# A change to a kernel

A Trainium2 kernel in raw Bass. Each change is traced through the code before it is run; then its result is given, and at the end why.

## The inputs

From the reference program:

~~~python
D_MODEL = 1024
BATCH = 1
SEQ = 1024
DEPTH = 1
DEC_BATCH = 8
DEC_SEQ = 4
PAST_LEN = 2048
PAGE_SIZE = 128
D_MIX = D_MODEL
D_A = D_MIX // 2
N_BLK_A = 8
BLK_W_A = D_A // N_BLK_A
CONV_W = 4
RG_C = 8.0
D_B = D_MIX - D_A
HEAD_DIM = 64
N_HEADS_B = D_B // HEAD_DIM
DILATED_CFG = ((128, 1), (512, 4), (2048, 16))
WIN_MAX = max(w for w, _ in DILATED_CFG)
Q_BLK = 128
ROPE_THETA = 10000.0
N_GROUPS = 4
N_EXP_PER_GROUP = 4
N_EXPERTS = N_GROUPS * N_EXP_PER_GROUP
TOP_K_INNER = 2
D_EXPERT = 512
DN_ALPHA = (2.0 * DEPTH) ** 0.25
DN_BETA = (8.0 * DEPTH) ** -0.25
LN_EPS = 1e-5
NEG_INF = -1e30
kernel_name = "hymba_rglru_dilated_hmoe_step"
F32 = jnp.float32
~~~

The reference program's inputs, by name, type and shape:

~~~text
x_prompt: float32 [1, 1024, 1024]
x_sample: float32 [8, 4, 1024]
state_conv: float32 [8, 3, 512]
state_rglru: float32 [8, 512]
cache_win_k: float32 [8, 2048, 8, 64]
cache_win_v: float32 [8, 2048, 8, 64]
c_prompt: float32 [1, 1024]
c_sample: float32 [8, 1024]
w_ada: float32 [1024, 6144]
b_ada: float32 [6144]
w_in: float32 [1024, 2560]
conv_w: float32 [4, 512]
conv_b: float32 [512]
w_rg_a: float32 [8, 64, 64]
b_rg_a: float32 [8, 64]
w_rg_x: float32 [8, 64, 64]
b_rg_x: float32 [8, 64]
rg_lambda: float32 [512]
g_norm_a: float32 [512]
g_norm_b: float32 [512]
w_out: float32 [1024, 1024]
ln1_g: float32 [1024]
ln1_b: float32 [1024]
w_router_group: float32 [1024, 4]
b_router_group: float32 [4]
w_router_expert: float32 [4, 1024, 4]
b_router_expert: float32 [4, 4]
w_exp_gate: float32 [16, 1024, 512]
w_exp_up: float32 [16, 1024, 512]
w_exp_down: float32 [16, 512, 1024]
ln2_g: float32 [1024]
ln2_b: float32 [1024]
~~~

## The kernel

This version passes the check below. Parts that the changes do not touch are left out, as marked.

~~~python
import math
from contextlib import ExitStack
import numpy as np
import concourse.bass as bass
from concourse import mybir
F32 = mybir.dt.float32
F32R = mybir.dt.float32r
I32 = mybir.dt.int32
ALU = mybir.AluOpType
ACT = mybir.ActivationFunctionType
X = mybir.AxisListType.X
P = 128
D = 1024
KD = D // P
SEQ = 1024
NT = SEQ // P
# ... lines 17 to 19 left out
TOK = SEQ + NS
DA = 512
CT = DA // P
DB = 512
H = 8
HD = 64
PAIRS = H // 2
PAST = 2048
NMOD = 6
NSEQ = 1 + B
# ... lines 30 to 46 left out
ROUTE_PARTS = (("valid", TOK // P + 1), ("before", P), ("restart", NE * (TOK // P + 1)), ("steps", NT),
# ... lines 48 to 51 left out
SKEYS = NEAR + TS * FARM + NS
def aligned(offset):
    return (offset + 31) // 32 * 32
def ds(a, n):
    return bass.ds(a, n)
class Sem:
    def __init__(self, sem, unit=1, credit=0):
        self.sem, self.unit, self.credit = sem, unit, credit
    def at(self, events):
        value = (events + self.credit) * self.unit
        assert not isinstance(value, int) or value > 0, "no wait is needed here"
        return value
# ... lines 64 to 82 left out
def block_semaphores(nc, ctx):
    taken = []
    def new(name):
        taken.append(nc.alloc_semaphore(name))
# ... lines 87 to 92 left out
def program(nc, a, out, dram):
    ctx = ExitStack()
    with ctx:
        def alloc(c):
            return lambda name, shape, dt=F32: c.enter_context(nc.sbuf_tensor(name, shape, dt))
        sb = alloc(ctx)
        ident = sb("ident", [P, P])
        cols = sb("cols", [P, 40])
        silu = sb("silu", [P, KD, NSEQ])
        s_ring0 = [Sem(nc.alloc_semaphore(f"ring{j}"), 16) for j in range(10)]
        s_wo = [Sem(nc.alloc_semaphore(f"wo{j}"), 16) for j in range(4)]
# ... lines 104 to 109 stand in the diff
        with ExitStack() as late:
            sbl = alloc(late)
            at_a = aligned(nc.sbuf_base)
            gelu_in = sbl("gelu_in", [P, CT, TOK])
            ssq = sbl("ssq", [P, NT + 1, CT])
            with ExitStack() as c2:
                sb2 = alloc(c2)
                at_q = aligned(nc.sbuf_base)
                qT = sb2("qT", [P, PAIRS, TOK])
# ... lines 119 to 125 stand in the diff
                ybT = sb2("ybT", [P, PAIRS, TOK])
                at_r = aligned(nc.sbuf_base)
                ring0 = {"at": at_r, "slots": sb2("ring0", [P, 4, 4, DB]),
# ... lines 129 to 135 stand in the diff
                mixing(nc, a, out, dram, ident, cols, gelu_in, ybT, ssq, logits, at_v, split, ring0, s_wo, s_rows, s_fill)
        with ExitStack() as c4:
            sb4 = alloc(c4)
            route = {
                "w": sb4("w12", [P, 2, NT + 1]),
# ... lines 141 to 149 left out
            with ExitStack() as c5:
                sb5 = alloc(c5)
                new_sem = block_semaphores(nc, c5)
                ew = {
                    "gu": sb5("e_wgu", [P, 2, KD, FE]),
                    "down": sb5("e_wd", [P, KF, D]),
                    "s_gate": Sem(new_sem("e_wgate"), 16),
                    "s_up": Sem(new_sem("e_wup"), 16),
                    "s_d": Sem(new_sem("e_wdn"), 16),
                }
                raw = [aligned(nc.sbuf_base) - 4 * KD * FE * i for i in (3, 2, 1)]
                late_x = [nc.alloc_sbuf_tensor_at(f"x1_late{t}", [P, D], F32, offset=raw[t // 4] + 4 * D * (t % 4)) for t in range(NT + 1)]
                late_dg = nc.alloc_sbuf_tensor_at("w_diagonal", [P, 2, NT + 1, P], F32, offset=raw[2] + 4 * D)
# ... lines 163 to 169 stand in the diff
    PIECE = 4 * P * KD
    NSR = B * (CONVW - 1) + B
    NTAIL = B * TS + (CONVW - 1) + 1 + B
    TAIL_S, TAIL_P, TAIL_HP, TAIL_HS = 0, NS, NS + 3, NS + 4
    NTT = NT + 1
    COPIES = (2, 3, 4, 5, 7, 8, 10, 11)
    LAST = 4
    HALF = MW // 2
# ... lines 178 to 180 left out
    BLOCKS = ["X0", "G0", "X1", "G1", "X2", "G2", "X3", "G3"]
    SECTIONS = (2, 1, 0)
    NPIECE = len(BLOCKS) + 4 * len(SECTIONS)
    event = {name: e for e, name in enumerate(EVENTS)}
    with ExitStack() as ctx:
        new_sem = block_semaphores(nc, ctx)
        sb = lambda n, s, dt=F32: ctx.enter_context(nc.sbuf_tensor(n, s, dt))
        ps = lambda n, s: ctx.enter_context(nc.psum_tensor(n, s, F32))
        place = lambda n, s, offset: nc.alloc_sbuf_tensor_at(n, s, F32, offset=offset)
        S = lambda n, unit=1: Sem(new_sem(n), unit)
        at_u = aligned(nc.sbuf_base)
# ... lines 192 to 197 stand in the diff
        at_wa = aligned(nc.sbuf_base)
        wa = sb("wa", [P, CT, P])
        wx = sb("wx", [P, CT, P])
        strow = sb("st_rows", [NTAIL, DA])
        xs = sb("xs", [P, CT, B, CONVW - 1 + TS])
# ... lines 203 to 206 left out
        modS = sb("modS", [P, 2, KD, NSEQ])
        cos = sb("n_cos", [P, NTT, HD // 2])
        sin = sb("n_sin", [P, NTT, HD])
        rot = sb("n_rot", [P, ROT, DB])
        tmp = place("n_tmp", [P, 2, DB], at_wa)
# ... lines 212 to 217 stand in the diff
        cs = place("cs", [NSEQ, D], at_wl + 4 * PIECE)
        cT = place("cT", [P, KD, QROWS], at_wl + 5 * PIECE)
        bias = place("m_bias", [P, 2, HALF], at_wl + 5 * PIECE + 1024)
        rows = place("rows", [40, P], at_wl + 5 * PIECE + 3072)
        mod = place("mod", [P, 2, HALF], at_wl + 3 * PIECE)
        slot = lambda i: at_q + 4 * TOK * i
        xc = [place(f"xc{p}", [P, TOK], slot(p)) for p in range(2)]
        tr, ti, av, tl, hh = (place(n, [P, TOK], slot(2 + i)) for i, n in enumerate(("tr", "ti", "av", "tl", "hh")))
        xa = [place(f"xa{p}", [P, CONVW - 1 + TOK], at_v + 4256 * p) for p in range(2)]
        gg = [place("gg0", [P, TOK], at_v + 2 * 4256), place("gg1", [P, TOK], slot(7))]
        sq = place("sq", [P, TOK], at_v + 2 * 4256 + 4 * TOK)
        sq3 = place("sq3", [P, TOK], slot(2))
# ... lines 230 to 293 left out
        def piece_done(n):
            if n < len(BLOCKS):
                return s_pe, event[BLOCKS[n]] + 1
            section, i = divmod(n - len(BLOCKS), 4)
            return (s_q, NTT * (section + 1)) if i == 3 else (s_pp, 3 * section + i + 1)
        @block.sync
        def _(sp):
# ... lines 301 to 314 left out
            def load_piece(n):
                if n >= RAW:
                    sp.wait_ge(s_wl.sem, s_wl.at(n - RAW + 1))
                if n < len(BLOCKS):
                    c, g = int(BLOCKS[n][1]), BLOCKS[n][0] == "G"
                    src = w_in[:, :, g * DA + c * P:g * DA + (c + 1) * P]
                else:
                    section, i = divmod(n - len(BLOCKS), 4)
# ... lines 323 to 326 left out
            def copy_cache(n):
                b, (src, dst) = n % B, ((kc, ko), (vc, vo))[n // B]
                sp.dma_start(dst[b:b + 1, 0:PAST - TS, :], src[b:b + 1, TS:PAST, :]).then_inc(s_cache.sem, s_cache.unit)
            sp.dma_start(crow[0:1, :], a["c_prompt"]).then_inc(s_c.sem, s_c.unit)
            sp.dma_start(crow[1:NSEQ, :], a["c_sample"]).then_inc(s_c.sem, s_c.unit)
            sp.dma_start(ident[:, :], a["k_ident"]).then_inc(s_c.sem, s_c.unit)
# ... lines 333 to 342 left out
            for j in range(QUAD):
                x, b = divmod(j, 2)
                src = b_ada[:, x * D:(x + 1) * D].rearrange("o (h b m) -> o h b m", h=2, b=2)[:, :, b, :]
                sp.dma_start(bias[QROWS * j:QROWS * j + NSEQ, :, :], src.to_broadcast([NSEQ, 2, HALF])).then_inc(s_bias.sem, s_bias.unit)
# ... lines 347 to 378 left out
                load_piece(n)
                if n in COPIES:
                    copy_cache(copied)
                    copied += 1
            sp.wait_ge(s_qt.sem, s_qt.at(NTT))
# ... lines 384 to 389 stand in the diff
            nc.gpsimd.memset(cT[:, :, :], 0.0).then_inc(s_z.sem, s_z.unit)
            nc.gpsimd.memset(bias[:, :, :], 0.0).then_inc(s_z.sem, s_z.unit)
            nc.gpsimd.memset(wa[:, :, :], 0.0).then_inc(s_z.sem, s_z.unit)
            nc.gpsimd.memset(wx[:, :, :], 0.0).then_inc(s_z.sem, s_z.unit)
            nc.gpsimd.memset(one[:, :], 1.0).then_inc(s_z.sem, s_z.unit)
# ... lines 395 to 398 left out
        def _(pe):
            def turn_x(t):
# ... lines 401 to 405 left out
                for k in range(KD):
                    last = nc.tensor.transpose(psA[:, 2 * (t % 3) + k // 4, (k % 4) * P:(k % 4) * P + n], xt[t % 4][0:n, k * P:(k + 1) * P], ident[0:n, 0:n])
# ... lines 408 to 416 left out
            def turn_mod(h):
# ... lines 418 to 420 left out
                for i in range(2):
                    last = nc.tensor.transpose(psX[:, i * P:(i + 1) * P], mod[:, h, i * P:(i + 1) * P], ident[:, :])
                last.then_inc(s_mt.sem, s_mt.unit)
            def constants_rows():
# ... lines 425 to 427 left out
                nc.tensor.transpose(psX[:, 0:40], rows[:, :], ident[0:40, 0:40])
                for c in range(CT):
                    last = nc.tensor.transpose(psX[:, 64 + c * NSR:64 + (c + 1) * NSR], strow[0:NSR, c * P:(c + 1) * P], ident[0:NSR, 0:NSR])
# ... lines 431 to 439 left out
            def branch(name):
                n, e = BLOCKS.index(name), event[name]
# ... lines 442 to 485 left out
            def turn_tail():
                pe.wait_ge(s_tl.sem, s_tl.at(CT))
                for c in range(CT):
                    last = nc.tensor.transpose(psX[0:NTAIL, c * P:(c + 1) * P], tail[:, c, :], ident[:, :])
                last.then_inc(s_tt.sem, s_tt.unit)
            def product(n):
# ... lines 492 to 499 left out
                for k in range(KD):
                    m = len(BLOCKS) + 4 * section + k // 2
# ... lines 502 to 513 left out
            def turn_qk(m):
# ... lines 515 to 521 left out
                for p in range(PAIRS):
                    last = nc.tensor.transpose(bank[:, p * P:p * P + n], rot[0:n, m % ROT, p * P:(p + 1) * P], ident[0:n, 0:n])
# ... lines 524 to 526 left out
            for k in range(KD):
                last = nc.tensor.transpose(psX[:, k * NSEQ:(k + 1) * NSEQ], cs[:, k * P:(k + 1) * P], ident[0:NSEQ, 0:NSEQ])
# ... lines 529 to 578 left out
        def _(act):
            kp, vp = (out[n].rearrange("o s h d -> (o s) (h d)") for n in ("k_p", "v_p"))
            def upper(n):
                act.wait_ge(s_wr[n % RAW].sem, s_wr[n % RAW].at(n // RAW + 1))
                if n >= RING:
                    s, value = piece_done(n - RING)
                    act.wait_ge(s.sem, s.at(value))
# ... lines 586 to 590 left out
            def scaled(k):
                nc.scalar.activation(xT[:, k, 0:SEQ], xT[:, k, 0:SEQ], ACT.Identity, scale=modS[:, 1, k, 0:1], bias=modS[:, 0, k, 0:1]).then_inc(s_u.sem, s_u.unit)
# ... lines 593 to 608 left out
            def evict_g(c):
# ... lines 610 to 614 left out
                nc.scalar.copy(wide(ga[:, c, :]), chunk(e)).then_inc(s_ae.sem, s_ae.unit)
# ... lines 616 to 618 left out
            def gate_out(name, dst, b):
                c, e = int(name[1]), event[name]
                act.wait_ge(s_pe.sem, s_pe.at(e + 1))
                nc.scalar.activation(wide(dst[:, :]), chunk(e), ACT.Tanh, scale=0.5, bias=sm[:, b, c:c + 1]).then_inc(s_ae.sem, s_ae.unit)
            def decays(c):
                act.wait_ge(s_ae.sem, s_ae.at(event[f"r{c}"] + 1))
                nc.scalar.activation(tl[:, :], tr[:, :], ACT.Tanh, scale=sm[:, 5, c:c + 1], bias=sm[:, 5, c:c + 1]).then_inc(s_ga.sem, s_ga.unit)
                nc.scalar.activation(av[:, :], tr[:, :], ACT.Exp, scale=sm[:, 4, c:c + 1], bias=sm[:, 4, c:c + 1]).then_inc(s_ga.sem, s_ga.unit)
# ... lines 627 to 639 left out
            def ends(c):
# ... lines 641 to 645 left out
                nc.scalar.activation((sq if c < CT - 1 else sq3)[:, :], ga[:, c, :], ACT.Square).then_inc(s_sq.sem, s_sq.unit)
                nc.scalar.copy(tail[:, c, TAIL_HP:TAIL_HP + 1], hh[:, SEQ - 1:SEQ]).then_inc(s_hp.sem, s_hp.unit)
                nc.scalar.copy(tail[:, c, TAIL_HS:], hh[:, SEQ:TOK].rearrange("p (b t) -> p b t", t=TS)[:, :, TS - 1]).then_inc(s_tl.sem, s_tl.unit)
            def evict_v(t):
# ... lines 650 to 657 left out
                nc.scalar.copy(v_all[0:n, t, :], psA[0:n, t % 6, :]).then_inc(s_va.sem, s_va.unit)
                act.wait_ge(s_va.sem, s_va.at(t + 1))
                act.dma_start(vp[t * P:(t + 1) * P, :] if t < NT else dram["v_new"], v_all[0:n, t, :]).then_inc(s_vo.sem, s_vo.unit)
            def turned_qk(m):
# ... lines 662 to 667 left out
                nc.scalar.copy((kT if m < NTT else qT)[:, :, t * P:t * P + n], bank[:, :].rearrange("p (k m) -> p k m", k=PAIRS)[:, :, 0:n]).then_inc(s_qe.sem, s_qe.unit)
                if m < NTT:
                    act.dma_start(kp[t * P:(t + 1) * P, :] if t < NT else dram["k_new"], rot[0:n, m % ROT, :]).then_inc(s_ko[m % ROT].sem, s_ko[m % ROT].unit)
# ... lines 671 to 686 left out
            nc.scalar.activation(sm[:, 0, :], cols[:, LM:LM + CT], ACT.Abs).then_inc(s_sm.sem, s_sm.unit)
# ... lines 688 to 690 left out
            nc.scalar.activation(sm[:, 2, :], sm[:, 1, :], ACT.Ln, bias=1.0).then_inc(s_sm.sem, s_sm.unit)
# ... lines 692 to 745 left out
        def _(v):
# ... lines 747 to 757 left out
            def constant_columns():
                v.wait_ge(s_pr.sem, s_pr.at(1))
                nc.vector.tensor_copy(cols[:, :], psX[:, 0:40]).then_inc(s_co.sem, s_co.unit)
# ... lines 761 to 764 left out
            def decay_constants():
                v.wait_ge(s_co.sem, s_co.at(1))
                v.wait_ge(s_sm.sem, s_sm.at(3))
                st.link(nc.vector.tensor_scalar(sm[:, 3, :], cols[:, LM:LM + CT], -1.0, 0.0, ALU.mult, ALU.max))
# ... lines 769 to 771 left out
                st.after(nc.vector.tensor_scalar(sm[:, 6, :], cols[:, BA:BA + CT], 0.5, None, ALU.mult))
                st.link(nc.vector.tensor_scalar(sm[:, 7, :], cols[:, BX:BX + CT], 0.5, None, ALU.mult))
                nc.vector.tensor_copy(sm[:, 8, :], sm[:, 7, :]).then_inc(s_sm.sem, s_sm.unit)
            def convolution(c):
                x, src = xc[c % 2], xa[c % 2]
                xq = x[:, SEQ:TOK].rearrange("p (b t) -> p b t", t=TS)
# ... lines 778 to 780 left out
                st.link(nc.vector.tensor_copy(xs[:, c, :, CONVW - 1:], src[:, CONVW - 1 + SEQ:].rearrange("p (b t) -> p b t", t=TS)))
                st.after(nc.vector.tensor_copy(tail[:, c, 0:NS].rearrange("p (b t) -> p b t", t=TS), xs[:, c, :, CONVW - 1:]))
                st.after(nc.vector.tensor_copy(tail[:, c, TAIL_P:TAIL_P + 3], src[:, SEQ:SEQ + 3]))
                for j in range(CONVW):
                    wj = cols[:, CV + 4 * j + c:CV + 4 * j + c + 1]
                    sp_, sq_ = src[:, j:j + SEQ], xs[:, c, :, j:j + TS]
                    if j == 0:
                        cb = cols[:, CB + c:CB + c + 1]
                        st.after(nc.vector.tensor_scalar(x[:, 0:SEQ], sp_, wj, cb, ALU.mult, ALU.add))
                        st.link(nc.vector.tensor_scalar(xq, sq_, wj, cb, ALU.mult, ALU.add))
                    elif j < CONVW - 1:
                        st.after(nc.vector.scalar_tensor_tensor(out=x[:, 0:SEQ], in0=sp_, scalar=wj, in1=x[:, 0:SEQ], op0=ALU.mult, op1=ALU.add))
                        st.link(nc.vector.scalar_tensor_tensor(out=xq, in0=sq_, scalar=wj, in1=xq, op0=ALU.mult, op1=ALU.add))
                    else:
                        st.link(nc.vector.scalar_tensor_tensor(out=x[:, 0:SEQ], in0=sp_, scalar=wj, in1=x[:, 0:SEQ], op0=ALU.mult, op1=ALU.add))
                        nc.vector.scalar_tensor_tensor(out=xq, in0=sq_, scalar=wj, in1=xq, op0=ALU.mult, op1=ALU.add).then_inc(s_xc.sem, s_xc.unit)
            def gelu_argument(c):
# ... lines 798 to 800 left out
                nc.vector.scalar_tensor_tensor(out=g, in0=g, scalar=1.0 / 0.044715, in1=ga[:, c, :], op0=ALU.add, op1=ALU.mult).then_inc(s_t2.sem, s_t2.unit)
# ... lines 802 to 804 left out
            def scan(c):
                x, g = xc[c % 2], ga[:, c, :]
# ... lines 807 to 815 left out
                st.after(nc.vector.tensor_tensor_scan(hh[:, 0:SEQ], av[:, 0:SEQ], ti[:, 0:SEQ], 0.0, ALU.mult, ALU.add))
                hq, aq, uq = (z[:, SEQ:TOK].rearrange("p (b t) -> p b t", t=TS) for z in (hh, av, ti))
# ... lines 818 to 853 left out
            nc.vector.tensor_copy(silu[:, :, :], cT[:, :, 0:NSEQ]).then_inc(s_cT.sem, s_cT.unit)
# ... lines 855 to 859 left out
            for h in range(2):
                v.wait_ge(s_mm.sem, s_mm.at(KD * (h + 1)))
                nc.vector.tensor_tensor(mod[:, h, :], psQ[:, 0:HALF], bias[:, h, :], ALU.add).then_inc(s_mod.sem, s_mod.unit)
# ... lines 863 to 870 left out
                xq = xT[:, ks, SEQ:TOK].rearrange("p k (b t) -> p k b t", t=TS)
# ... lines 872 to 906 left out
            for m in range(2 * NTT):
# ... lines 908 to 912 left out
                    lower(19)
                rotate(m)
                if m == 0:
                    v.wait_ge(s_ss.sem, s_ss.at(CT))
                    st.after(nc.vector.tensor_copy(ssq[:, 0:NT, :], psQ[:, 0:NT * CT].rearrange("p (t c) -> p t c", c=CT)))
# ... lines 918 to 924 stand in the diff
    STEPS = PAIRS * NT
    PIECES = GROUPS * KD
    assert STEPS == 2 * PIECES
    HALF = 4
    with ExitStack() as ctx:
        new_sem = block_semaphores(nc, ctx)
# ... lines 931 to 936 stand in the diff
        mn = sb("mn", [P, 3, 2, 2])
        den = sb("den", [P, 3, 2])
        rB = sb("rB", [P, 2, 2, HD])
        rD = sb("rD", [P, 2, P])
        rden = sb("rden", [P, 2, 2])
        psS = ps("a_psS", [P, 2, 2, 512])
        psT = ps("a_psT", [P, 2, HALF, P])
        psY = ps("a_psY", [P, 2, P])
        psM = ps("a_psM", [P, MW])
        assert RING * QUAD * MW <= 16 * DB
        wring = nc.alloc_sbuf_tensor_at("a_wring", [P, RING, QUAD * MW], F32, offset=ring0["at_far"])
# ... lines 948 to 954 stand in the diff
        s_mw = [S(f"a_mw{p}", 16) for p in range(RING)]
        s_mb = S("a_mb", 16)
        s_mz = S("a_mz")
        s_mm = S("a_mm")
        s_me = S("a_me")
# ... lines 960 to 976 left out
        wide0 = [sum(c == 2 for c in chunks[:s]) for s in range(STEPS + 1)]
        turned = lambda s: 2 * chunk0[s]
        cv = a["cache_win_v"].rearrange("b s h d -> b s (h d)")
        ok, ov = (out[n].rearrange("b s h d -> b s (h d)") for n in ("k_s", "v_s"))
        def width(t, c):
# ... lines 982 to 988 stand in the diff
                sp.dma_start(ov[b:b + 1, 0:PAST - TS, :], cv[b:b + 1, TS:PAST, :]).then_inc(s_cp.sem, s_cp.unit)
            sp.wait_ge(s_mz.sem, s_mz.at(1))
            for n in range(PIECES):
                g, k = divmod(n, KD)
# ... lines 993 to 1000 left out
            for c in range(4):
                rows = a["cache_win_k"][c].rearrange("s h d -> s (h d)")[PAST - NEAR:PAST, :]
                sp.dma_start(ring0["slots"][:, c, :, :], rows.rearrange("(p i) n -> p i n", i=4)).then_inc(s_ring0[c].sem, s_ring0[c].unit)
# ... lines 1004 to 1006 left out
            for c in range(4):
                rows = a["cache_win_k"][c].rearrange("s h d -> s (h d)")[0:PAST - NEAR, :]
                sp.dma_start(ring0["far"][0:FARM, c, :, :], rows.rearrange("(m i) n -> m i n", i=16)[:, 0:4, :]).then_inc(s_ring0[4 + c].sem, s_ring0[4 + c].unit)
            copy(CT + 2)
            copy(CT + 3)
            for g in range(GROUPS):
                sp.wait_ge(s_me.sem, s_me.at(g + 1))
                for j in range(QUAD):
                    at = (FIRST + QUAD * g + j) * MW
                    sp.dma_start(dram["mod"][:, at:at + MW], mod[QROWS * j:QROWS * j + NSEQ, g, :]).then_inc(s_mo.sem, s_mo.unit)
            for dst, new in ((ok, "k_new"), (ov, "v_new")):
                sp.dma_start(dst[:, PAST - TS:PAST, :], dram[new].rearrange("(b t) n -> b t n", t=TS)).then_inc(s_cp.sem, s_cp.unit)
# ... lines 1019 to 1021 left out
            for i in range(2):
                sp.wait_ge(s_s.sem, s_s.at(2 * chunk0[STEPS // 2 * (i + 1)]))
                rows = a["cache_win_k"][4 + i].rearrange("s h d -> s (h d)")[PAST - NEAR:PAST, :]
                sp.dma_start(ring0["in_k"][i][:, :, :], rows.rearrange("(p i) n -> p i n", i=4)).then_inc(s_ring0[8 + i].sem, s_ring0[8 + i].unit)
        @block.gpsimd
        def _(pool):
# ... lines 1028 to 1030 left out
            nc.gpsimd.tensor_copy(cT[:, :, 0:NSEQ], silu[:, :, :]).then_inc(s_cT.sem, s_cT.unit)
            nc.gpsimd.tensor_copy(kown[:, :, :], kT[:, :, SEQ:TOK]).then_inc(s_kown.sem, s_kown.unit)
        @block.tensor
        def _(pe):
            def scores(s, c):
# ... lines 1036 to 1040 left out
                for hh in range(2):
                    half = slice(HD * hh, HD * hh + HD)
                    nc.tensor.matmul(psS[:, hh, k % 2, 0:m], qT[half, p, t * P:(t + 1) * P],
                                     kT[half, p, 512 * c:512 * c + m], start=True, stop=True).then_inc(s_s.sem, s_s.unit)
            def turn(s, c):
                p, t = rows[s]
                for hh in range(2):
# ... lines 1048 to 1052 left out
                    for j in range(width(t, c)):
                        b = HALF * c + j
                        last = nc.tensor.transpose(psT[:, n % 2, j, :], lg[:, s % 3, hh, b * P:(b + 1) * P], ident[:, :])
                    last.then_inc(s_t.sem, s_t.unit)
            def turn_divisor(s):
# ... lines 1058 to 1060 left out
                nc.tensor.transpose(psY[:, 1, :], rB[:, s % 2, :, :].rearrange("p h d -> p (h d)"), ident[:, :]).then_inc(s_rt.sem, s_rt.unit)
            def values(s):
# ... lines 1063 to 1066 left out
                for b in range(t + 1):
                    for hh in range(2):
                        last = nc.tensor.matmul(psY[HD * hh:HD * hh + HD, 0, :], v_all[:, b, (2 * p + hh) * HD:(2 * p + hh + 1) * HD],
# ... lines 1070 to 1100 left out
        def _(v):
            def mask(s, c):
# ... lines 1103 to 1105 left out
                for hh in range(2):
# ... lines 1107 to 1110 left out
                    lo = SEQ - keys + 512 * c
                    nc.vector.tensor_tensor_reduce(
                        out=lg[:, s % 3, hh, 512 * c:512 * c + m], in0=psS[:, hh, k % 2, 0:m], in1=bias[:, lo:lo + m],
# ... lines 1114 to 1131 left out
                if s >= 2:
                    v.wait_ge(s_rt.sem, s_rt.at(s - 1))
                nc.vector.tensor_copy(rB[:, s % 2, :, :], rden[:, s % 2, :].unsqueeze(2).to_broadcast([P, 2, HD])).then_inc(s_rb.sem, s_rb.unit)
            def write(s):
                p, t = rows[s]
# ... lines 1137 to 1143 stand in the diff
                divisor(s)
                if s + 2 < STEPS:
                    mask(s + 2, 0)
                spread(s)
                copy_odd(s, 0)
# ... lines 1149 to 1161 left out
        def _(act):
            def exponential(s, hh):
# ... lines 1164 to 1171 left out
                nc.scalar.activation(lg[:, s % 3, hh, 0:keys], lg[:, s % 3, hh, 0:keys], ACT.Exp, scale=-1.0,
                                     bias=mn[:, s % 3, hh, 0:1], accum_out=den[:, s % 3, hh:hh + 1]).then_inc(s_e.sem, s_e.unit)
# ... lines 1174 to 1198 left out
def sampling(nc, a, ident, qT, kown, v_all, ya, ybT, ssq, at_v, split, ring0, s_ring0, s_wo):
    G = B // 4
    KT_ = 8
    RING = 12
# ... lines 1203 to 1205 left out
    with ExitStack() as ctx:
        new_sem = block_semaphores(nc, ctx)
        sb = lambda n, s, dt=F32: ctx.enter_context(nc.sbuf_tensor(n, s, dt))
        ps = lambda n, s: ctx.enter_context(nc.psum_tensor(n, s, F32))
        place = lambda n, s, offset, dt=F32: nc.alloc_sbuf_tensor_at(n, s, dt, offset=offset)
        S = lambda n, unit=1: Sem(new_sem(n), unit)
        ring1 = sb("s_ring", [P, RING - 10, 4, DB])
        wo = ring0["wo"]
        yah, ybh, yal, ybl = (split[n] for n in ("yah", "ybh", "yal", "ybl"))
        sq = place("s_sqb", [P, CT, SEQ], at_v)
        kTs = sb("s_kTs", [P, 2, 4, PAIRS, P])
        qz = sb("s_qz", [P, B, PAIRS, NS])
        bias = sb("s_bias", [P, SKEYS])
# ... lines 1219 to 1234 left out
        s_in = S("s_in", 16)
        s_b = S("s_b", 16)
        s_ring = [*s_ring0, *(S(f"s_r{j}", 16) for j in range(10, RING))]
# ... lines 1238 to 1270 left out
        at = [0, P, 2 * P, 3 * P] + [NEAR + FARM * i for i in range(4)]
# ... lines 1272 to 1274 left out
        places = [*(ring0["slots"][:, i, :, :] for i in range(4)), *(ring0["far"][:, i, :, :] for i in range(4)),
                  *(r[:, :, :] for r in ring0["in_k"]), *(ring1[:, i, :, :] for i in range(RING - 10))]
# ... lines 1277 to 1289 left out
        def _(sp):
            sp.dma_start(bias[:, :], a["k_sbias"][:, 0, :]).then_inc(s_b.sem, s_b.unit)
            def load(n):
                if n >= RING:
                    s, value = consumed(n - RING)
                    sp.wait_ge(s.sem, s.at(value))
# ... lines 1296 to 1299 left out
            for n in range(10, PIECES):
                if n == 10:
                    sp.dma_start(own[:, :], a["k_own"]).then_inc(s_in.sem, s_in.unit)
                    sp.dma_start(sel[:, :, :], a["k_sel"]).then_inc(s_in.sem, s_in.unit)
                if n == 20:
                    sp.wait_ge(s_lg.sem, s_lg.at(1))
                    sp.dma_start(bias[:, :], a["k_sbias"][:, 1, :]).then_inc(s_b.sem, s_b.unit)
                load(n)
            s, value = consumed(v_piece(1, 0, 3))
            sp.wait_ge(s.sem, s.at(value))
# ... lines 1310 to 1322 left out
        def _(pe):
            def turn(u, h):
# ... lines 1325 to 1329 left out
                for cc in range(2):
# ... lines 1331 to 1333 left out
                    for p in range(PAIRS):
                        last = nc.tensor.transpose(psK[:, 2 * h + cc, p, 0:n], slot(piece)[0:n, i % 4, p * P:(p + 1) * P], ident[0:n, 0:n])
# ... lines 1336 to 1350 left out
            def own_scores(g):
                lo = SKEYS - NS
                for p in range(PAIRS):
                    for c in range(4):
                        last = nc.tensor.matmul(psS[NS * c:NS * (c + 1), 1, lo - 512:SKEYS - 512], qz[:, 4 * g + c, p, :], kown[:, p, :],
                                                start=(p == 0), stop=(p == PAIRS - 1))
                last.then_inc(s_so.sem, s_so.unit)
            def turn_weights(g, r):
# ... lines 1359 to 1368 left out
                for j, i in enumerate(ROUNDS[r]):
                    last = nc.tensor.transpose(turn_to[g][r][0:keys[i], j, :], lg[:, start[i]:start[i] + keys[i]], ident[:, :])
                last.then_inc(s_pt.sem, s_pt.unit)
            def values(g, part):
# ... lines 1373 to 1376 left out
                for i in range(4) if part == 0 else range(4, KT_ + 1):
                    for c in range(4):
# ... lines 1379 to 1383 left out
                        else:
                            rhs = v_all[0:NS, NT, :]
# ... lines 1386 to 1391 left out
            def select(g):
                pe.wait_ge(s_om.sem, s_om.at(g + 1))
                pe.wait_ge(s_in.sem, s_in.at(2))
# ... lines 1395 to 1440 left out
        def _(act):
# ... lines 1442 to 1447 left out
            def upper(x, c):
# ... lines 1449 to 1453 left out
                src, dst = ((ya, yah), (ybT, ybh))[x]
                nc.scalar.copy(dst[:, c, 0:SEQ], src[:, c, 0:SEQ]).then_inc(s_hi.sem, s_hi.unit)
            for u in range(KT_ * G):
                evict(u)
                if u < CT // 2:
                    for c in (2 * u, 2 * u + 1):
                        nc.scalar.activation(sq[:, c, :], ybT[:, c, 0:SEQ], ACT.Square).then_inc(s_sq.sem, s_sq.unit)
                if 7 <= u < 7 + CT:
                    upper(0, u - 7)
                if u == KT_ + 1:
                    act.wait_ge(s_lg.sem, s_lg.at(1))
                    nc.scalar.activation(lg[:, :], lg[:, :], ACT.Exp, scale=-1.0, bias=mn[:, 0:1], accum_out=den[:, 0:1]).then_inc(s_pr.sem, s_pr.unit)
# ... lines 1466 to 1469 left out
            nc.scalar.activation(lg[:, :], lg[:, :], ACT.Exp, scale=-1.0, bias=mn[:, 1:2], accum_out=den[:, 1:2]).then_inc(s_pr.sem, s_pr.unit)
# ... lines 1471 to 1475 left out
        def _(v):
# ... lines 1477 to 1483 left out
            def mask(g):
# ... lines 1485 to 1488 left out
                nc.vector.tensor_tensor_reduce(
                    out=lg[:, :], in0=psS[:, :, :].rearrange("p a n -> p (a n)")[:, 0:SKEYS], in1=bias[:, :],
# ... lines 1491 to 1497 left out
            def row_sums(x):
                if x == 0:
                    st.link(nc.vector.tensor_reduce(rab[:, 0, :], ssq[:, 0:NT, :], X, ALU.add))
# ... lines 1501 to 1513 left out
            def diagonal(x):
# ... lines 1515 to 1517 left out
                nc.vector.tensor_tensor(dg[:, :, :], ident[:, :].unsqueeze(1).to_broadcast([P, NT, P]),
                                        rab[:, x, :].unsqueeze(2).to_broadcast([P, NT, P]), ALU.mult).then_inc(s_dg.sem, s_dg.unit)
            def scale(x, c, parts):
# ... lines 1521 to 1523 left out
                y = (ya, ybT)[x]
                for j, p in enumerate(parts):
                    nc.vector.tensor_tensor(y[:, c, 512 * j:512 * (j + 1)], y[:, c, 512 * j:512 * (j + 1)], p, ALU.mult).then_inc(s_ma.sem, s_ma.unit)
            def lower(x, c):
                v.wait_ge(s_hi.sem, s_hi.at(CT * x + c + 1))
                src, hi, dst = ((ya, yah, yal), (ybT, ybh, ybl))[x]
                nc.vector.tensor_tensor(dst[:, c, 0:SEQ], src[:, c, 0:SEQ], hi[:, c, 0:SEQ], ALU.subtract)
            def weigh(g):
# ... lines 1532 to 1534 left out
                v.wait_ge(s_in.sem, s_in.at(2))
# ... lines 1536 to 1539 left out
            def add(g):
                v.wait_ge(s_y.sem, s_y.at(g + 1))
                src = psS[:, 0, 0:PAIRS * NS].rearrange("p (c n) -> p c n", c=PAIRS)
                if g == 0:
                    nc.vector.tensor_copy(ybT[:, :, SEQ:TOK], src).then_inc(s_yy.sem, s_yy.unit)
                else:
                    v.wait_ge(s_yy.sem, s_yy.at(g))
                    nc.vector.tensor_tensor(ybT[:, :, SEQ:TOK], ybT[:, :, SEQ:TOK], src, ALU.add).then_inc(s_yy.sem, s_yy.unit)
            v.wait_ge(s_z.sem, s_z.at(1))
            for p in range(PAIRS):
                for hh in range(2):
                    part = slice(64 * hh, 64 * hh + 64)
                    h = 2 * p + hh
                    last = nc.vector.tensor_copy(qz[part, :, p, TS * h:TS * (h + 1)],
                                                 qT[part, p, SEQ:TOK].rearrange("p (b t) -> p b t", t=TS))
# ... lines 1555 to 1589 left out
def mixing(nc, a, out, dram, ident, cols, ya, ybT, ssq, logits, at_v, split, ring0, s_wo, s_rows, s_fill):
# ... lines 1591 to 1593 left out
    with ExitStack() as ctx:
        new_sem = block_semaphores(nc, ctx)
        sb = lambda n, s, dt=F32: ctx.enter_context(nc.sbuf_tensor(n, s, dt))
        ps = lambda n, s: ctx.enter_context(nc.psum_tensor(n, s, F32))
        place = lambda n, s, offset, dt=F32: nc.alloc_sbuf_tensor_at(n, s, dt, offset=offset)
        S = lambda n, unit=1: Sem(new_sem(n), unit)
        at_w = ring0["at"] + 2 * 16 * DB
        xt = place("x_xt", [P, 2, D], ring0["at"])
        z = place("x_z", [P, 2, D], ring0["at"] + 8 * D)
        assert ring0["at_far"] == at_w + 4 * 4 * D
        rest = place("x_wo_rest", [P, KD // 2, D], ring0["at_far"])
        wo = lambda i: ring0["wo"][:, i, :] if i < KD // 2 else rest[:, i - KD // 2, :]
        wol = place("x_wol", [P, KD, D], at_w, F32R)
        yah, ybh, yal, ybl = (split[n] for n in ("yah", "ybh", "yal", "ybl"))
        woh = sb("x_woh", [P, KD, D], F32R)
        u2 = place("x_u2", [P, 2, D], at_v)
        u2T = place("x_u2T", [P, KD, P], at_v + 8 * D)
        zz = place("x_zz", [P, D], at_v + 12 * D)
        lt = place("x_lt", [P, P], at_v + 16 * D)
# ... lines 1613 to 1686 left out
        def _(sp):
# ... lines 1688 to 1694 left out
            def store(t):
                n = rows_of(t)
                sp.wait_ge(s_u2.sem, s_u2.at(t + 1))
                sp.dma_start(dram["u2"][t * P:t * P + n, :], u2[0:n, t % 2, :]).then_inc(s_o2[t % 2].sem, s_o2[t % 2].unit)
# ... lines 1699 to 1702 left out
                sp.dma_start(dram["x1"][t * P:t * P + n, :], x1[0:n, t % 2, :]).then_inc(s_o1[t % 2].sem, s_o1[t % 2].unit)
# ... lines 1704 to 1722 left out
            for t in range(NTT):
# ... lines 1724 to 1726 left out
                if t < NT:
                    sp.dma_start(dram["y"][NE * P + FILL * t:NE * P + FILL * (t + 1), :], a["k_zero"]).then_inc(s_fill.sem, s_fill.unit)
# ... lines 1729 to 1749 left out
        def _(v):
# ... lines 1751 to 1775 left out
            def selector():
                st.link(nc.vector.tensor_tensor(sel[:, :], ident[:, 0:NL], ident[:, 32:32 + NL], ALU.add))
                st.link(nc.vector.tensor_tensor(sel[:, :], sel[:, :], ident[:, 64:64 + NL], ALU.add))
                nc.vector.tensor_tensor(sel[:, :], sel[:, :], ident[:, 96:96 + NL], ALU.add).then_inc(s_sel.sem, s_sel.unit)
# ... lines 1780 to 1863 left out
        def _(act):
            def upper_w(i):
                k = FEATURES[i]
                act.wait_ge(s_w[i].sem, s_w[i].at(1))
                nc.scalar.activation(woh[:, i, :], wo(i), ACT.Copy, scale=cols[:, GA + k:GA + k + 1]).then_inc(s_wh.sem, s_wh.unit)
            def deviation(t):
                n = rows_of(t)
                act.wait_ge(s_nm.sem, s_nm.at(t + 1))
                nc.scalar.activation(zz[0:n, :], z[0:n, t % 2, :], ACT.Square, bias=one_of(NM, t), accum_out=one_of(SS, t)).then_inc(s_zz.sem, s_zz.unit)
                act.wait_ge(s_zz.sem, s_zz.at(t + 1))
                nc.scalar.activation(one_of(SS, t), one_of(SS, t), ACT.Sqrt, scale=1.0 / D, bias=eps[0:n, :]).then_inc(s_sd.sem, s_sd.unit)
            def normalize(t):
                zt = z[0:rows_of(t), t % 2, :]
                act.wait_ge(s_nb.sem, s_nb.at(t + 1))
                nc.scalar.activation(zt, zt, ACT.Identity, scale=one_of(RS, t), bias=one_of(NB, t)).then_inc(s_n.sem, s_n.unit)
# ... lines 1879 to 1891 left out
            nc.scalar.activation(sqs[:, :, :], ybT[:, :, sample], ACT.Square).then_inc(s_sq.sem, s_sq.unit)
# ... lines 1893 to 1989 left out
def routing(nc, a, ident, logits, route, ew, new_sem, sb, at_early, at_late, psW, psC, psI):
    NTT = NT + 1
    FAR = 1024.0
    S = lambda n, unit=1, credit=0: Sem(new_sem(n), unit, credit)
    spot = [at_early]
    def early(name, shape, dt=F32):
        at, spot[0] = spot[0], aligned(spot[0] + 4 * math.prod(shape[1:]))
        return nc.alloc_sbuf_tensor_at(name, shape, dt, offset=at)
    table = sb("table", [P, ROUTE])
    at, taken = {}, 0
    for name, wide_ in ROUTE_PARTS:
        at[name] = table[:, taken:taken + wide_]
        taken += wide_
    valid, before, iota = at["valid"], at["before"], at["iota"]
# ... lines 2004 to 2072 left out
    s_in = S("o_in", 16)
# ... lines 2074 to 2089 left out
    def load(sp):
        sp.dma_start(table[:, :], a["k_route"]).then_inc(s_in.sem, s_in.unit)
        for j, name in enumerate(("gate", "up")):
            sp.dma_start(ew["gu"][:, j, :, :], a[f"w_exp_{name}"][0, :, :].rearrange("(k p) f -> p k f", p=P)).then_inc(ew[f"s_{name}"].sem, 16)
    def prepare(pool):
# ... lines 2095 to 2099 left out
        pool.wait_ge(s_in.sem, s_in.at(1))
# ... lines 2101 to 2111 left out
    def sums(pe):
        pe.wait_ge(s_m.sem, s_m.at(1))
        pe.wait_ge(s_in.sem, s_in.at(1))
# ... lines 2115 to 2125 left out
    def slots(v):
# ... lines 2127 to 2162 left out
        v.wait_ge(s_in.sem, s_in.at(1))
# ... lines 2164 to 2179 left out
        st.after(nc.vector.scalar_tensor_tensor(out=spill[:, :], in0=full[:, :], scalar=-float(P), in1=count[:, :], op0=ALU.mult, op1=ALU.add))
# ... lines 2181 to 2191 left out
        st.after(nc.vector.scalar_tensor_tensor(out=jump[:, :], in0=shifted_by[:, :], scalar=float(P), in1=at["small"], op0=ALU.mult, op1=ALU.add))
        st.link(nc.vector.tensor_tensor(full[:, :], full[:, :], spill[:, :], ALU.subtract))
        st.after(nc.vector.scalar_tensor_tensor(out=jump[:, :], in0=start[:, :], scalar=-float(P), in1=jump[:, :], op0=ALU.mult, op1=ALU.add))
        st.link(nc.vector.tensor_scalar(slots_full[:, :], full[:, :], float(P), None, ALU.mult))
        st.after(nc.vector.scalar_tensor_tensor(out=jump[:, :], in0=slots_full[:, :], scalar=-float(P // SMALL), in1=jump[:, :], op0=ALU.mult, op1=ALU.add))
        st.link(nc.vector.tensor_tensor(beyond[:, :, :], slotE[:, :, :], over(slots_full[:, :], NTT), ALU.is_ge))
        st.after(nc.vector.scalar_tensor_tensor(out=moved[:, :, :], in0=slotE[:, :, :], scalar=float(P // SMALL - 1), in1=over(jump[:, :], NTT), op0=ALU.mult, op1=ALU.add))
# ... lines 2199 to 2230 left out
        st.after(nc.vector.scalar_tensor_tensor(out=lead, in0=free_rank[:, :], scalar=0.0, in1=no_full[:, :], op0=ALU.is_equal, op1=ALU.mult))
# ... lines 2232 to 2243 left out
        st.after(nc.vector.scalar_tensor_tensor(out=pair_f[:, 1:2], in0=miss[:, :], scalar=float(NE + 1), in1=pair_f[:, 1:2], op0=ALU.mult, op1=ALU.add))
# ... lines 2245 to 2290 left out
def experts(nc, a, out, dram, ident, logits, route, ew, s_rows, s_fill, tables, s_tables, late_x, s_late):
    with ExitStack() as ctx:
        new_sem = block_semaphores(nc, ctx)
        sb = lambda n, s, dt=F32: ctx.enter_context(nc.sbuf_tensor(n, s, dt))
        ps = lambda n, s: ctx.enter_context(nc.psum_tensor(n, s, F32))
        S = lambda n, unit=1: Sem(new_sem(n), unit)
# ... lines 2297 to 2300 left out
        HALF = KD // 2
# ... lines 2302 to 2371 left out
        load_routes, prepare, place_tokens, exponentials, sums, slots, listed, second_visit, visiting, visited, s_ready, s_all, s_list = routing(
            nc, a, ident, logits, route, ew, new_sem, sb, at_down, at_y, tile_expert(psY[:, 0, :]), tile_expert(psY[:, 1, :]), psH[:, 0, 0:COLS])
# ... lines 2374 to 2392 left out
        def when_new(eng, t, fn, *more):
            b, before = turn_of(eng, t), turn_of(eng, t - 1)
# ... lines 2395 to 2397 left out
        def _(sp):
# ... lines 2399 to 2422 left out
            sp.dma_start(gt[:, :], dram["mod"][0:1, (NMOD - 1) * D:NMOD * D].to_broadcast([P, D])).then_inc(s_tables.sem, s_tables.unit)
# ... lines 2424 to 2432 left out
            for t in range(NT + 1):
# ... lines 2434 to 2443 left out
                sp.dma_start(late_x["rows"][t][0:m, :], dram["x1"][t * P:t * P + m, :]).then_inc(s_late[t].sem, s_late[t].unit)
        @block.scalar
        def _(act):
# ... lines 2447 to 2483 left out
            def y_half(t, half):
# ... lines 2485 to 2488 left out
                act.dma_start(dram["y"][ds(t * P, P), half * 512:(half + 1) * 512], y[:, half, :]).then_inc(s_o[half].sem, s_o[half].unit)
            def y_small(v):
# ... lines 2491 to 2495 left out
                for j in range(QUAD):
                    act.dma_start(dram["y"][ds(FULL * P + e * SMALL, SMALL), j * QD:(j + 1) * QD], ys[SMALL * j:SMALL * (j + 1), :]).then_inc(s_so.sem, 16)
# ... lines 2498 to 2537 left out
            for j in range(QUAD):
                act.dma_start(dram["y"][ds(FULL * P + e * SMALL, SMALL), j * QD:(j + 1) * QD], ys[SMALL * j:SMALL * (j + 1), :]).then_inc(s_so.sem, 16)
# ... lines 2540 to 2688 left out
        def _(pe):
# ... lines 2690 to 2741 left out
            def turn_small_hidden(v):
# ... lines 2743 to 2745 left out
                nc.tensor.transpose(small_h, hs_s[:, :], ident[:, :]).then_inc(s_sht.sem, s_sht.unit)
# ... lines 2747 to 2829 left out
def finish(nc, a, out, dram, ident, route, tables, s_tables, late_x, s_late, s_cache=None, cached=0):
# ... lines 2831 to 2835 left out
    with ExitStack() as ctx:
# ... lines 2837 to 2839 left out
        def sb(name, shape, dt=F32):
            at, spot[0] = spot[0], aligned(spot[0] + 4 * math.prod(shape[1:]))
            return nc.alloc_sbuf_tensor_at(name, shape, dt, offset=at)
        ps = lambda n, s: ctx.enter_context(nc.psum_tensor(n, s, F32))
        S = lambda n, unit=1: Sem(new_sem(n), unit)
# ... lines 2845 to 2878 left out
        def _(sp):
# ... lines 2880 to 2890 left out
            if cached:
                sp.wait_ge(s_cache.sem, s_cache.at(cached))
# ... lines 2893 to 2963 left out
        def _(act):
            act.wait_ge(s_e.sem, s_e.at(1))
            nc.scalar.activation(warm[:, :], eps[:, :], ACT.Sqrt)
            def deviation(t):
# ... lines 2968 to 2971 left out
                nc.scalar.activation(zz[0:n, :], z[0:n, t % LAG, :], ACT.Square, bias=one(NM, t), accum_out=one(SS, t)).then_inc(s_sq.sem, s_sq.unit)
                act.wait_ge(s_sq.sem, s_sq.at(t + 1))
                nc.scalar.activation(one(SS, t), one(SS, t), ACT.Sqrt, scale=1.0 / D, bias=eps[0:n, :]).then_inc(s_sd.sem, s_sd.unit)
            def normalize(t):
# ... lines 2976 to 2979 left out
                nc.scalar.activation(bank(t), zt, ACT.Identity, scale=one(RS, t), bias=one(NB, t)).then_inc(s_n.sem, s_n.unit)
# ... lines 2981 to 2984 left out
def constants():
# ... lines 2986 to 2996 left out
    def bias(count):
# ... lines 2998 to 3043 left out
_SCRATCH = [("mod", (1 + B, NMOD * D)), ("x1", (TOK, D)), ("u2", (TOK, D)),
            ("y", (FULL * P + SMALLS * SMALL, D)), ("k_new", (NS, DB)), ("v_new", (NS, DB))]
def kernel(**inputs):
# ... lines 3047 to 3053 left out
    dram = {n: nc.dram_tensor(f"scratch_{n}", s, F32, kind="Internal").ap() for n, s in _SCRATCH}
# ... lines 3055 to 3057 left out
~~~

## The check

Each version is built for the chip and then run in the instruction-level simulator with its race detector on. The run must end, and the outputs must be finite and agree with the reference within bounds. A version can fail by a data race, a semaphore race, a deadlock, NaN or inf, wrong values, a read of memory that it has not written, or a refusal by the build. The simulator fills memory that was never written with NaN and refuses most reads of bytes that still belong to an earlier tile.

## Change 1, to the kernel above

~~~diff
--- before.py
+++ after.py
@@ -104,6 +104,7 @@
         s_rows = {n: [Sem(nc.alloc_semaphore(f"{n}_rows{p}"), 16) for p in range(2)] for n in ("x1", "u2")}
         s_tables = Sem(nc.alloc_semaphore("tables"), 16)
         s_cache = Sem(nc.alloc_semaphore("cache"), 16)
+        s_window = Sem(nc.alloc_semaphore("window_bias"), 16)
         s_fill = Sem(nc.alloc_semaphore("y_fill"), 16)
         s_late = [Sem(nc.alloc_semaphore(f"late_x1_{t}"), 16) for t in range(NT + 1)]
         logits = sb("logits", [P, NT + 1, NG + NE])
@@ -119,7 +120,7 @@
                 kT = sb2("kT", [P, PAIRS, TOK])
                 at_v = aligned(nc.sbuf_base)
                 v = sb2("v", [P, NT + 1, DB])
-                front(nc, a, out, dram, ident, cols, silu, gelu_in, ssq, qT, kT, v, at_q, at_v, s_cache)
+                at_window = front(nc, a, out, dram, ident, cols, silu, gelu_in, ssq, qT, kT, v, at_q, at_v, s_cache, s_window)
                 at_k = at_q + 4 * PAIRS * TOK
                 kown = sb2("k_own", [P, PAIRS, NS])
                 at_b = aligned(nc.sbuf_base)
@@ -129,7 +130,7 @@
                          "at_far": aligned(nc.sbuf_base), "far": sb2("ring_far", [P, 4, 4, DB]),
                          "wo": nc.alloc_sbuf_tensor_at("wo_early", [P, 4, D], F32, offset=at_r + 2 * 16 * DB),
                          "in_k": [nc.alloc_sbuf_tensor_at(f"ring_k{i}", [P, 4, DB], F32, offset=at_k + 2 * i * 4 * TOK) for i in range(2)]}
-                attention(nc, a, out, dram, ident, silu, qT, kT, kown, v, ybT, ring0, s_ring0)
+                attention(nc, a, out, dram, ident, silu, qT, kT, kown, v, ybT, ring0, s_ring0, at_window, s_window)
                 split = {n: nc.alloc_sbuf_tensor_at(n, [P, CT, TOK], F32R, offset=at)
                          for n, at in (("yah", at_q), ("ybh", at_q + 4 * CT * TOK), ("yal", at_a), ("ybl", at_b))}
                 sampling(nc, a, ident, qT, kown, v, gelu_in, ybT, ssq, at_v, split, ring0, s_ring0, s_wo)
@@ -163,7 +164,7 @@
                 late_x = {"rows": late_x, "diagonal": late_dg, "end": aligned(nc.sbuf_base)}
                 experts(nc, a, out, dram, ident, logits, route, ew, s_rows, s_fill, tables, s_tables, late_x, s_late)
             finish(nc, a, out, dram, ident, route, tables, s_tables, late_x, s_late, s_cache, 12)
-def front(nc, a, out, dram, ident, cols, silu, ga, ssq, qT, kT, v_all, at_q, at_v, s_cache):
+def front(nc, a, out, dram, ident, cols, silu, ga, ssq, qT, kT, v_all, at_q, at_v, s_cache, s_window):
     CV, CB, BA, BX, LM = 0, 16, 20, 24, 28
     CH = TOK // 3
     RING, RAW = 6, 2
@@ -192,6 +193,7 @@
         uh = sb("u_h", [P, KD, TOK], F32R)
         ul = sb("u_l", [P, KD, TOK], F32R)
         wr = sb("n_wr", [P, RAW, 1024])
+        at_window = aligned(nc.sbuf_base) + 2 * PIECE
         wh = sb("n_wh", [P, RING, 1024], F32R)
         at_wl = aligned(nc.sbuf_base)
         wl = sb("n_wl", [P, RING, 1024], F32R)
@@ -212,6 +214,7 @@
         wada = [[place(f"n_wada{h}{k}", [P, QUAD * HALF], at_u + (2 * (k // 4) + h) * 2 * KD * TOK + (k % 4) * 4 * QUAD * HALF)
                  for k in range(KD)] for h in range(2)]
         xT = place("n_xT", [P, KD, TOK], at_q)
+        window = place("n_window", [P, SEQ], at_window)
         xt = [place(f"n_xt{i}", [P, D], at_v + i * 4 * D) for i in range(4)]
         crow = place("crow", [NSEQ, D], at_wl + 2 * PIECE)
         th = place("th", [NSEQ, D], at_wl + 3 * PIECE)
@@ -384,6 +387,9 @@
             for _ in range(LAST):
                 copy_cache(copied)
                 copied += 1
+            s, value = piece_done(len(BLOCKS) + 6)
+            sp.wait_ge(s.sem, s.at(value))
+            sp.dma_start(window[:, :], a["k_bias"]).then_inc(s_window.sem, s_window.unit)
             sp.wait_ge(s_out.sem, s_out.at(B + 3))
         @block.gpsimd
         def _(pool):
@@ -918,7 +924,8 @@
                     st.link(nc.vector.tensor_copy(ssq[0:NS, NT, :], psQ[0:NS, NT * CT:NTT * CT]))
                     v.wait_ge(s_tt.sem, s_tt.at(1))
                     nc.vector.tensor_copy(strow[:, :], psX[0:NTAIL, :]).then_inc(s_tr.sem, s_tr.unit)
-def attention(nc, a, out, dram, ident, silu, qT, kT, kown, v_all, ybT, ring0, s_ring0):
+        return at_window
+def attention(nc, a, out, dram, ident, silu, qT, kT, kown, v_all, ybT, ring0, s_ring0, at_window, s_window):
     FIRST = 2 * D // MW
     GROUPS = (NMOD * D // MW - FIRST) // QUAD
     RING = 4
@@ -931,6 +938,8 @@
         sb = lambda n, s, dt=F32: ctx.enter_context(nc.sbuf_tensor(n, s, dt))
         ps = lambda n, s: ctx.enter_context(nc.psum_tensor(n, s, F32))
         S = lambda n, unit=1: Sem(new_sem(n), unit)
+        spare = at_window - aligned(nc.sbuf_base)
+        before = sb("bias_before", [P, spare // 4])
         bias = sb("bias", [P, SEQ])
         lg = sb("lg", [P, 3, 2, SEQ])
         pT = sb("pT", [P, 2, 2, NT, P])
@@ -948,7 +957,6 @@
         mbias = sb("a_mbias", [P, GROUPS, MW])
         mod = sb("a_mod", [P, GROUPS, MW])
         cT = sb("a_cT", [P, KD, QROWS])
-        s_in = S("a_in", 16)
         s_cp = S("a_cp", 16)
         s_cT = S("a_cT")
         s_kown = S("a_kown")
@@ -982,7 +990,6 @@
             return min(HALF, t + 1 - HALF * c)
         @block.sync
         def _(sp):
-            sp.dma_start(bias[:, :], a["k_bias"]).then_inc(s_in.sem, s_in.unit)
             w_ada = a["w_ada"].rearrange("(k p) n -> p k n", p=P)
             b_ada = a["b_ada"].rearrange("(o n) -> o n", o=1)
             def copy(b):
@@ -1137,7 +1144,7 @@
                 v.wait_ge(s_rc.sem, s_rc.at(s + 1))
                 v.wait_ge(s_o.sem, s_o.at(s + 1))
                 nc.vector.tensor_tensor(ybT[:, p, t * P:(t + 1) * P], psY[:, 0, :], rD[:, s % 2, :], ALU.mult).then_inc(s_y.sem, s_y.unit)
-            v.wait_ge(s_in.sem, s_in.at(1))
+            v.wait_ge(s_window.sem, s_window.at(1))
             mask(0, 0)
             mask(1, 0)
             for s in range(STEPS):
~~~

### Trace

1. The diff, hunk by hunk.
- `program` gains `s_window`, unit 16, allocated beside `s_cache`.
- `front` takes `s_window` and returns `at_window`.
- `attention` takes both.
- The `front` signature changes to match.
- `at_window = aligned(nc.sbuf_base) + 2 * PIECE` is computed between `wr` and `wh`.
- `window`, [P, SEQ] fp32, is placed there.
- The sync queue of `front` gains a wait on `piece_done(len(BLOCKS) + 6)` and the load of `k_bias`.
- `return at_window` ends `front`.
- `attention` gains `spare` and the filler `before`, ahead of `bias`.
- `s_in` of `attention` goes.
- Its load goes.
- The vector wait moves to `s_window`.

2. Which bytes does `window` cover? `PIECE = 4 * P * KD` is 4*128*8 = 4096. `wh` has 6 slots of 1024*4 = 4096 bytes, starting at the aligned base after `wr`. So `window` is exactly `wh` slot 2, of 4096 bytes.

3. Who uses slot 2? `NPIECE` is 8 + 12 = 20 and the ring is 6, as `n >= RING` with `piece_done(n - RING)` shows. Slot 2 holds pieces 2, 8 and 14. Piece 20 does not exist. The wait names piece 8 + 6 = 14, the last tenant. Pieces 15 to 19 use slots 3, 4, 5, 0 and 1.

4. What does the wait ask for? `divmod(6, 4)` is (1, 2), so `piece_done` gives `(s_pp, 6)`. For comparison, piece 10 gives `s_pp` 3, piece 12 gives 4 and piece 13 gives 5. Piece 19, the last, makes `upper` wait for piece 13 only. The value 6 is therefore one above the largest that a ring wait of this form needs. Does `s_pp` reach 6? The increments are in the left-out lines 502 to 513. The formula assigns three per section and the sections number three, and nothing printed restricts them. This stays a small open risk of a hang.

5. Could the new wait close a cycle? It stands after all calls of `load_piece` and the last cache copies, behind `s_qt` at NTT. What follows it is only `s_out`. PE's product work needs pieces already loaded by this queue, and no printed line makes PE, ACT or VectorE wait for `s_window` in `front`. There is no cycle from printed lines.

6. Is the overwrite ordered against ACT and PE, two earlier users of slot 2? ACT writes the upper half of piece 14, PE reads it, and PE's increment is attached to its own work. The Trainium skill's TensorE page says matmuls complete in program order, so count 6 covers the reads before it. ACT's write precedes PE's read. The DMA is issued only after the wait on the queue. `wl` is another region, and the printed overlays `crow`, `th`, `mod`, `cs`, `cT`, `bias` and `rows` all start at `at_wl` or above, past `wh`. The `wada` places end at 3*16896 + 16384 = 67072 from `at_u`, before `wr` at 67584.

7. Where does `bias` land in `attention`? Let E be the end of `v`. In `front`, `uh` and `ul` are 8*1056*4 = 33792 each and `wr` is 8192, so `wh` starts at E + 75776 and `at_window` is E + 83968. In `program`, after `v`: `kown` 512, `ybT` 16896, ring slots 32768, far 32768. The base is E + 82944. `spare` is 1024, positive and a multiple of 32. `before` takes 256 floats and `bias` starts at E + 83968. The addresses agree, provided that no unseen allocation stands between; the hunk numbering shows lines 119 to 130 and 192 to 197 complete.

8. Does anything write E+83968 to E+88064 between the load and the first mask? `a_wring` starts at `at_far` and has 4*4*512*4 = 32768 bytes, so it ends at E + 82944. `ring0` slots, `wo_early` and `in_k` lie lower. `lg` begins after `bias`. `before` is never accessed. Nothing printed touches the table.

9. Is the data written before it is read under another name? The DMA writes all 128 partitions and 1024 columns through `n_window`; the masks read `bias[:, lo:lo + m]` through `bias`. These are fixed addresses in raw code, and both names denote the same physical bytes. Whether the builder treats the new name as unwritten is not shown. By bytes they are written.

10. Completion: `v.wait_ge(s_window.sem, s_window.at(1))` is a wait for 16. `s_window` has one DMA, so 16 means the full landing, as the Trainium skill's DMA page states. It is allocated by `nc.alloc_semaphore` in `program`, outside `block_semaphores`, so it is not in the list of either block. The DMA may be in flight when `front` ends, and the reader still waits. All masks follow that wait on the vector queue. The removed `s_in` has no other printed user in `attention`.

11. Space in `attention`, added up. Persistent tiles: ident 512, cols 160, silu 288, logits 720 padded to 736, `gelu_in` 16896, ssq 160, qT and kT 33792, v 18432: E = 70976. MW is 512, since D is split into 2*2*HALF and so HALF is 256. Then 82944 gives 153920; `before` 154944; `bias` 159040; `lg` 24576 gives 183616; `pT` 16384 gives 200000; mn 64, den 32, rB 1024, rD 1024, rden 32 give 202176; mbias and mod, 4096 each, give 210368; cT 1024 gives 211392. The Trainium skill's SBUF page gives about 208 KiB, 212992. There remain 1600 bytes, less any small reserved base. It fits, narrowly.

12. Python form. `return at_window` sits at the level of the body of `with ExitStack() as ctx`, after the vector function, so the contexts close normally. One semaphore is removed and one added for `attention`; other blocks carry one more.

13. Forecast. The riskiest new access is the DMA into `wh` slot 2. It is closed by the wait on `s_pp` at 6, and the read by the wait on `s_window`. The open points are the unseen sixth increment, the 1600-byte margin and the second name. No printed line leads to a failure, so a pass is expected.

Verdict before the run: it passes the check (chance of passing: 82 in 100).

### Result

The version read memory that it had not written, or went out of bounds.

~~~text
RuntimeError: Attempt to read data for sbuf tensor bias (id: 83) accessed memory that's potentially conflicting with
  - n_window_67 (line 190, 
~~~

## Trying a fix

The message names the reader, `bias` (id 83), and the holder of its bytes, `n_window_67`; line 190 belongs to the latter and is the `place` lambda of `front`. The rest is cut off. `front` loads `k_bias` through `window`, at E + 83968. In `attention`, `before` takes 1024 bytes from E + 82944, so `bias = sb("bias", [P, SEQ])` names the same 4096 bytes. Change 1 removed the load that wrote through `bias`, so the masks read bytes that still belong to `n_window`. A wait on `s_window` orders the read but changes no owner. A repair has to make writer and reader use one tensor while the space stays reserved. Handing the handle over keeps the early load; a copy or reload would give that up. `in_k`, `wo_early` and `late_x` are already shared handles.

~~~diff
--- before.py
+++ after.py
@@ -121,5 +121,5 @@
                 at_v = aligned(nc.sbuf_base)
                 v = sb2("v", [P, NT + 1, DB])
-                at_window = front(nc, a, out, dram, ident, cols, silu, gelu_in, ssq, qT, kT, v, at_q, at_v, s_cache, s_window)
+                at_window, window = front(nc, a, out, dram, ident, cols, silu, gelu_in, ssq, qT, kT, v, at_q, at_v, s_cache, s_window)
                 at_k = at_q + 4 * PAIRS * TOK
                 kown = sb2("k_own", [P, PAIRS, NS])
@@ -131,5 +131,5 @@
                          "wo": nc.alloc_sbuf_tensor_at("wo_early", [P, 4, D], F32, offset=at_r + 2 * 16 * DB),
                          "in_k": [nc.alloc_sbuf_tensor_at(f"ring_k{i}", [P, 4, DB], F32, offset=at_k + 2 * i * 4 * TOK) for i in range(2)]}
-                attention(nc, a, out, dram, ident, silu, qT, kT, kown, v, ybT, ring0, s_ring0, at_window, s_window)
+                attention(nc, a, out, dram, ident, silu, qT, kT, kown, v, ybT, ring0, s_ring0, at_window, window, s_window)
                 split = {n: nc.alloc_sbuf_tensor_at(n, [P, CT, TOK], F32R, offset=at)
                          for n, at in (("yah", at_q), ("ybh", at_q + 4 * CT * TOK), ("yal", at_a), ("ybl", at_b))}
@@ -925,6 +925,6 @@
                     v.wait_ge(s_tt.sem, s_tt.at(1))
                     nc.vector.tensor_copy(strow[:, :], psX[0:NTAIL, :]).then_inc(s_tr.sem, s_tr.unit)
-        return at_window
-def attention(nc, a, out, dram, ident, silu, qT, kT, kown, v_all, ybT, ring0, s_ring0, at_window, s_window):
+        return at_window, window
+def attention(nc, a, out, dram, ident, silu, qT, kT, kown, v_all, ybT, ring0, s_ring0, at_window, window, s_window):
     FIRST = 2 * D // MW
     GROUPS = (NMOD * D // MW - FIRST) // QUAD
@@ -941,5 +941,6 @@
         spare = at_window - aligned(nc.sbuf_base)
         before = sb("bias_before", [P, spare // 4])
-        bias = sb("bias", [P, SEQ])
+        held = sb("bias_held", [P, SEQ])
+        bias = window
         lg = sb("lg", [P, 3, 2, SEQ])
         pT = sb("pT", [P, 2, 2, NT, P])
~~~

The DMA and every mask now go through `n_window`, and `bias_held` only reserves its 4096 bytes without an access, so addresses, space total and semaphore counts stay as they were. The message shows that allocating `bias` later did not take the bytes from `n_window`, so allocating `bias_held` should not either. The remaining risks are a conflict that the first refusal hid and some treatment of a placed tensor used after `wh` is closed; `late_x` is used in that way already. Chance of passing: 88 in 100.

The patched version passed the check.

The run confirms that one shared handle ends the refusal and that `bias_held` may lie over its bytes (`before` ends where they start); the patched version was not run on a chip. Addresses, waits and bytes moved stay as before, so the patch only satisfies the tile tracking, and it gives up no part of the change. One clause of the cause is false, "a copy or reload would give that up": a copy out of `window` would keep the early load.

## Why change 1 failed

The deciding rule is the stated check's: most reads are refused when their bytes still belong to another tile. Before the change, `sp.dma_start(bias[:, :], a["k_bias"])` wrote through the handle that the masks read, which protected them. A chip would read the intended bytes by the trace's arithmetic, after the full 16 that the Trainium skill's DMA page requires. Only the checker objects.

The trace in hindsight. Step 9 went wrong: "both names denote the same physical bytes. Whether the builder treats the new name as unwritten is not shown." It found the right place and asked the right question, then closed it "By bytes they are written." The stated check and the deleted load in the diff were enough to answer it. Step 13 listed "the second name" as open and still forecast a pass.

Step 4's open risk, the sixth `s_pp` increment, is settled in the simulator: the patched version keeps that wait and ends. The space of step 11 suffices there too, since `before` and `bias_held` take the same 5120 bytes per partition as `before` and `bias`. The address sums in steps 7 and 11 recount correctly.

To carry over. When bytes are written through one tile and read through another that overlaps it, as when a load is moved into an earlier phase, check that the read uses the handle that was written. Equal offsets and a completed semaphore do not satisfy this simulator's tile ownership.
